# A change to a kernel

A Trainium2 kernel in Tile. Each change is traced through the code before it is run; then its result is given, and at the end why.

## The inputs

From the reference program:

~~~python
D_MODEL = 1024
BATCH = 1
SEQ = 256
DEPTH = 2
N_A_LAYERS = DEPTH // 2
N_B_LAYERS = DEPTH - N_A_LAYERS
D_FF = 2816
D_RNN = 1344
N_LRU_BLOCKS = 16
LRU_BLOCK = D_RNN // N_LRU_BLOCKS
CONV_WIDTH = 4
LRU_C = 8.0
N_HEADS = 16
HEAD_DIM = 64
D_ATTN = N_HEADS * HEAD_DIM
Q_BLOCK = 128
EPS = 1e-6
kernel_name = "yoco_rglru_forgetting_attention_macaron"
_drawn_inputs = setup_inputs
def setup_inputs(seed: int = 0) -> dict:
    key = jax.random.key(seed)
    ks = iter(jax.random.split(key, 40))
    f32 = jnp.float32
    def nrm(shape, fan_in):
        return jax.random.normal(next(ks), shape, f32) * (fan_in ** -0.5)
    def gain(shape):
        return 1.0 + 0.05 * jax.random.normal(next(ks), shape, f32)
    def small(shape):
        return 0.02 * jax.random.normal(next(ks), shape, f32)
    L, NA, NB = DEPTH, N_A_LAYERS, N_B_LAYERS
    x = jax.random.normal(next(ks), (BATCH, SEQ, D_MODEL), f32)
    u = jax.random.uniform(next(ks), (NA, D_RNN), f32, minval=0.9, maxval=0.999)
    a0 = u ** (1.0 / LRU_C)
    rg_lambda = jnp.log(a0) - jnp.log1p(-a0)
    return {
        "x": x,
        "ffn1_pre_g": gain((L, D_MODEL)),
        "ffn1_w_gate": nrm((L, D_MODEL, D_FF), D_MODEL),
        "ffn1_w_up": nrm((L, D_MODEL, D_FF), D_MODEL),
        "ffn1_w_down": nrm((L, D_FF, D_MODEL), D_FF),
        "ffn1_post_g": gain((L, D_MODEL)),
        "mix_pre_g": gain((L, D_MODEL)),
        "mix_post_g": gain((L, D_MODEL)),
        "ffn2_pre_g": gain((L, D_MODEL)),
        "ffn2_w_gate": nrm((L, D_MODEL, D_FF), D_MODEL),
        "ffn2_w_up": nrm((L, D_MODEL, D_FF), D_MODEL),
        "ffn2_w_down": nrm((L, D_FF, D_MODEL), D_FF),
        "ffn2_post_g": gain((L, D_MODEL)),
        "rg_w_in": nrm((NA, D_MODEL, 2 * D_RNN), D_MODEL),
        "rg_conv_w": nrm((NA, CONV_WIDTH, D_RNN), CONV_WIDTH),
        "rg_conv_b": small((NA, D_RNN)),
        "rg_w_a": nrm((NA, N_LRU_BLOCKS, LRU_BLOCK, LRU_BLOCK), LRU_BLOCK),
        "rg_b_a": small((NA, D_RNN)),
        "rg_w_x": nrm((NA, N_LRU_BLOCKS, LRU_BLOCK, LRU_BLOCK), LRU_BLOCK),
        "rg_b_x": small((NA, D_RNN)),
        "rg_lambda": rg_lambda,
        "rg_w_out": nrm((NA, D_RNN, D_MODEL), D_RNN),
        "kv_norm_g": gain((D_MODEL,)),
        "w_kv": nrm((D_MODEL, 2 * D_ATTN), D_MODEL),
        "w_fgate": nrm((D_MODEL, N_HEADS), D_MODEL),
        "b_fgate": jax.random.uniform(next(ks), (N_HEADS,), f32, minval=1.0, maxval=4.0),
        "attn_w_q": nrm((NB, D_MODEL, D_ATTN), D_MODEL),
        "attn_w_o": nrm((NB, D_ATTN, D_MODEL), D_ATTN),
    }
def setup_inputs(seed=0):
    import zlib
    import numpy as np
    out = dict(_drawn_inputs(seed))
    spreads = {}
    factors = {'rg_b_a': 8.0, 'rg_b_x': 8.0}
    for name, (base, spread) in spreads.items():
        noise = np.random.default_rng([zlib.crc32(name.encode()), seed]).standard_normal(out[name].shape)
        drawn = base * np.exp(spread * noise) if base else spread * noise
        out[name] = __import__('jax').numpy.asarray(drawn.astype(out[name].dtype))
    for name, factor in factors.items():
        out[name] = (out[name] * factor).astype(out[name].dtype)
    return out
~~~

## The kernel

This version passes the check below. Parts that the changes do not touch are left out, as marked.

~~~python
import math
from contextlib import ExitStack
import concourse.bass as bass
import concourse.tile as tile
from concourse import mybir
from concourse.masks import make_identity
from concourse._compat import with_exitstack
F32 = mybir.dt.float32
F32R = mybir.dt.float32r
BF16 = mybir.dt.bfloat16
AF = mybir.ActivationFunctionType
ALU = mybir.AluOpType
AX = mybir.AxisListType
P = 128
D = 1024
S = 256
DFF = 2816
DRNN = 1344
BLK = 84
RT = 126
NRT = 11
NH = 16
HD = 64
EPS = 1e-6
RAW = 5
WB = 9
HT = 5
LAG = 7
MID = 4
NEG = -1e30
LOAD = 1.9
LATE = 4.0
SHARE = 0.8
def width(i):
    return RT if i < 10 else BLK
@with_exitstack
def trunk_kernel(ctx: ExitStack, tc: tile.TileContext, A: dict, out: bass.AP):
    nc = tc.nc
    ctx.enter_context(nc.allow_non_contiguous_dma(reason="small blocks of the gate weights"))
    ctx.enter_context(tc.manual_schedule(engines={mybir.EngineType.PE}))
    cpool = ctx.enter_context(tc.tile_pool(name="const", bufs=1))
    wpool = ctx.enter_context(tc.tile_pool(name="w", bufs=1))
    hpool = ctx.enter_context(tc.tile_pool(name="h", bufs=1))
    spool = ctx.enter_context(tc.tile_pool(name="small", bufs=4))
    psum = ctx.enter_context(tc.tile_pool(name="psum", bufs=1, space=bass.MemoryType.PSUM))
    dram = ctx.enter_context(tc.tile_pool(name="dram", bufs=1, space=bass.MemoryType.DRAM))
    uid = [0]
    def nm(s):
        uid[0] += 1
        return f"{s}_{uid[0]}"
    def mmbank():
        return psum.tile([P, 512], F32, tag="mm", name=nm("mm"), bufs=4)
    def gtbank():
        return psum.tile([P, 512], F32, tag="gt", name=nm("gt"), bufs=2)
    def trbank():
        return psum.tile([P, 512], F32, tag="tr", name=nm("tr"), bufs=2)
    pace = {"t": 7.0}
    def tensor_work(n):
        pace["t"] += n * 0.445e-3
    pend = []
    queue = []
    purse = [0.0]
    def defer(n, fn):
        pend.append([n, fn])
    def tick():
        for p in list(pend):
            p[0] -= 1
            if p[0] < 0:
                pend.remove(p)
                p[1]()
        purse[0] = min(purse[0] + SHARE, SHARE)
        if state["p"] >= OPEN:
# ... lines 73 to 77 left out
    def flush(key):
        n = max([i for i, q in enumerate(queue) if q[1] == key], default=-1)
        with tc.high_priority():
            for _ in range(n + 1):
                queue.pop(0)[2]()
    h = [hpool.tile([P, D], F32, tag=f"h{t}", name=f"h{t}") for t in range(2)]
    def load_h(t, a, b, q=nc.sync):
        q.dma_start(h[t][:, a * P:b * P], A["x"][0, t * P:(t + 1) * P, a * P:b * P])
    grow0 = spool.tile([P, 512], F32, tag="junk", name="grow0", bufs=1)[:16, :P]
    nc.scalar.dma_start(grow0, A["ffn1_pre_g"].rearrange("l (k p) -> (l k) p", p=P))
    ident = cpool.tile([P, P], F32, name="ident")
    make_identity(nc, ident)
    identr = cpool.tile([P, P], F32R, name="identr")
    nc.vector.tensor_copy(identr, ident)
    mhalf = cpool.tile([P, 1], F32, name="mhalf")
    nc.gpsimd.memset(mhalf, -0.5)
    warm = cpool.tile([P, 1], F32, name="warm")
    nc.scalar.activation(warm, mhalf, AF.Silu)
    def keep_busy(n):
        ps = trbank()
        for _ in range(n):
            nc.tensor.matmul(ps, nc.const_aps.tensor(1.0, (P, P), BF16), nc.const_aps.tensor(1.0, (P, 512), BF16),
                             start=True, stop=True)
    gT = cpool.tile([P, 56], F32, name="gT")
    def gains_T(rows, n, c):
        tp = trbank()
        nc.tensor.transpose(tp[:, :n], rows, ident[:n, :n])
        nc.vector.tensor_scalar(gT[:, c:c + n], tp[:, :n], 32.0, None, ALU.mult)
    GI = {("ffn1", 0): 0, ("ffn1", 1): 8, ("mix", 0): 16, ("mix", 1): 24,
          ("ffn2", 0): 32, ("ffn2", 1): 40, "kv": 48}
    xhi = hpool.tile([P, 8, S], F32R, name="xhi")
    xlo = hpool.tile([P, 8, S], F32R, name="xlo")
    def main_x(t, k):
        return xhi[:, k, t * P:(t + 1) * P], xlo[:, k, t * P:(t + 1) * P]
    def main_dest(gi, t):
        return (gi, xhi[:, :, t * P:(t + 1) * P], xlo[:, :, t * P:(t + 1) * P])
    class Unit:
        pass
    def new_raw():
        return wpool.tile([P, 1024], F32, tag="raw", name=nm("raw"), bufs=RAW)
    def load_raw(src, parts, n, pieces=1):
        v = new_raw()[:parts, :n]
        if len(src.shape) == 3:
            a, m = src.shape[1] // pieces, n // pieces
            for c in range(pieces):
                nc.sync.dma_start(v[:, c * m:(c + 1) * m].rearrange("p (a b) -> p a b", a=a),
                                  src[:, c * a:(c + 1) * a, :])
        else:
            nc.sync.dma_start(v, src)
        return v
    def split(rawv, parts, n, pieces=1, pin=False):
        u = Unit()
        hi = wpool.tile([P, 1024], F32R, tag="whi", name=nm("whi"), bufs=WB)
        lo = wpool.tile([P, 1024], F32R, tag="wlo", name=nm("wlo"), bufs=WB)
        m = n // pieces
        for c in range(0, n, m):
            up = nc.scalar.activation(hi[:parts, c:c + m], rawv[:, c:c + m], AF.Copy)
            if settled[0] or pin:
                tc.keep_in_program_order(up)
                settled[0] = False
            nc.vector.tensor_tensor(lo[:parts, c:c + m], rawv[:, c:c + m], hi[:parts, c:c + m].bitcast(F32), ALU.subtract)
        u.hi, u.lo = hi[:parts, :n], lo[:parts, :n]
        return u
    def mm3(ps, xh, xl, wh, wl, first, last):
        tensor_work(3 * wh.shape[1])
        nc.tensor.matmul(ps, xh, wh, start=first, stop=False)
        nc.tensor.matmul(ps, xh, wl, start=False, stop=False)
        nc.tensor.matmul(ps, xl, wh, start=False, stop=last)
    def mm3w(ps, wh, wl, xh, xl, first, last):
        tensor_work(3 * xh.shape[1])
        nc.tensor.matmul(ps, wh, xh, start=first, stop=False)
        nc.tensor.matmul(ps, wh, xl, start=False, stop=False)
        nc.tensor.matmul(ps, wl, xh, start=False, stop=last)
    def rstd_of(ss, n, f=1.0, add=nc.gpsimd):
        v = spool.tile([P, 1], F32, tag="nv", name=nm("nv"))
        add.tensor_scalar(v, ss[:, 0:1], ss[:, 1:2] if n == 2 else 0.0, D * EPS * f * f, ALU.add, ALU.add)
        r = spool.tile([P, 1], F32, tag="rstd", name=nm("rstd"), bufs=8)
        nc.gpsimd.tensor_tensor(r, v, mhalf, ALU.pow)
        return r
    def square_sum(src, acc, f=1.0):
        junk = spool.tile([P, D], BF16, tag="junk", name=nm("junk"), bufs=1)
        nc.scalar.activation(junk[:, :src.shape[1]], src, AF.Square, scale=f, accum_out=acc)
    def new_ss():
        return spool.tile([P, 2], F32, tag="ss", name=nm("ss"))
    def to_tp(src, n):
        tp = gtbank()
        for j in range(4):
            nc.tensor.transpose(tp[:, j * P:(j + 1) * P], src[:, n * 512 + j * P:n * 512 + (j + 1) * P], ident)
        return tp
    def x_upper(tp, dest, n):
        gi, xh, xl = dest
        xg = hpool.tile([P, 4, P], F32, tag="t1", name=nm("xg"), bufs=2)
        g = gT[:, gi + 4 * n:gi + 4 * n + 4].unsqueeze(2).to_broadcast([P, 4, P])
        nc.vector.tensor_tensor(xg, tp.rearrange("p (a b) -> p a b", a=4), g, ALU.mult)
        nc.scalar.activation(xh[:, 4 * n:4 * n + 4, :], xg, AF.Copy)
        return xg
    def x_lower(xg, dest, n):
        gi, xh, xl = dest
        nc.vector.tensor_tensor(xl[:, 4 * n:4 * n + 4, :], xg, xh[:, 4 * n:4 * n + 4, :].bitcast(F32), ALU.subtract)
    def to_x(tps, dest):
        with tc.high_priority():
            xg = [x_upper(tps[n], dest, n) for n in range(2)]
            for n in range(2):
                x_lower(xg[n], dest, n)
    def to_x_tiles(tps, dest):
        gi, xh, xl = dest
        def operands(k):
            return tps[k // 4][:, k % 4 * P:(k % 4 + 1) * P], gT[:, gi + k:gi + k + 1]
        with tc.high_priority():
            for k in range(8):
                src, g = operands(k)
                nc.scalar.activation(xh[:, k, :], src, AF.Copy, scale=g)
            for k in range(8):
                src, g = operands(k)
                nc.vector.scalar_tensor_tensor(xl[:, k, :], src, g, xh[:, k, :].bitcast(F32), ALU.mult, ALU.subtract)
    rs = [None, None]
    settled = [False]
    def stat(t):
        ss = new_ss()
        square_sum(h[t], ss[:, 0:1])
        rs[t] = rstd_of(ss, 1)
    def enter(t, dests, pf, gb, half, last=False, normed=False, wait=3):
        f = 1.0 / 16 if half else 1.0 / 32
        ss = new_ss()
        t1 = []
        urgent = tc.high_priority()
        urgent.__enter__()
        for n in range(2):
            square_sum(pf[n], ss[:, n:n + 1], f)
        for n in range(2):
            if n == 1 and last:
                r = rstd_of(ss, 2, f, nc.vector)
            t1.append(hpool.tile([P, 512], F32, tag="t1", name=nm("t1"), bufs=2))
            nc.vector.tensor_tensor(t1[n], pf[n], gb[:, n * 512:(n + 1) * 512], ALU.mult)
        if not last:
            r = rstd_of(ss, 2, f)
        sp, aq = nc.sync, nc.scalar
        pieces = [(n * 512, 512, None) for n in range(2)]
        if last:
            pieces = ([(0, 1024, sp)] if t == 0 else
                      [(0, 256, sp), (256, 256, aq), (512, 256, sp), (768, 256, aq)])
        for c, m, q in pieces:
            hn = h[t][:, c:c + m]
            for a in range(c, c + m, 512):
                n = min(m, 512)
                nc.vector.scalar_tensor_tensor(h[t][:, a:a + n], t1[a // 512][:, a % 512:a % 512 + n], r[:, 0:1],
                                               h[t][:, a:a + n], ALU.mult, ALU.add)
            if last:
# ... lines 226 to 229 left out
        def inputs():
            tps = [to_tp(h[t], n) for n in range(2)]
            for dest in dests:
                to_x(tps, dest)
            stat(t)
        def norm():
            with tc.high_priority():
                normed_x()
        def normed_x():
# ... lines 239 to 243 left out
            for n in range(2):
                hn.append(hpool.tile([P, 512], F32, tag="t1", name=nm("hn"), bufs=2))
                nc.vector.tensor_scalar(hn[n], h[t][:, n * 512:(n + 1) * 512], rs[t][:, 0:1], None, ALU.mult)
            def go():
                tps = []
                for n in range(2):
                    tp = gtbank()
                    for j in range(4):
                        nc.tensor.transpose(tp[:, j * P:(j + 1) * P], hn[n][:, j * P:(j + 1) * P], ident)
                    tps.append(tp)
                to_x_tiles(tps, dests[0])
            defer(6, go)
        if normed:
            norm()
            settled[0] = True
        else:
            defer(wait, inputs)
    def gain_bcast(src):
        gb = hpool.tile([P, D], F32, tag="gb", name=nm("gb"), bufs=1)
        nc.sync.dma_start(gb, src.partition_broadcast(P))
        return gb
    items = []
# ... lines 266 to 268 left out
    OPEN = 4
# ... lines 270 to 274 left out
    def prepare_next(must=False):
        i = state["p"]
        if i >= len(items) or i >= WB and done.get(i - WB, 0) < 2:
            assert not must, i
            return
        if n_q[0] + 3 < i < n_q[0] + 8 and state["a"] < i - near and not must:
            return
        if i not in landed:
            landed[i] = max(landed.get(i - 1, 4.0) + LOAD, pace["t"] if i < RAW else split_at[i - RAW] + LATE)
        if landed[i] > pace["t"] and not must:
            return
# ... lines 286 to 290 left out
    def slot(t, i):
        while state["p"] <= i:
            prepare_next(True)
        items[i][1](t, units[i])
        done[i] = done.get(i, 0) + (1 if t is not None else 2)
        if done[i] == 2:
            units.pop(i)
        tick()
    def run(n, lag_in=LAG, lag_out=LAG):
        s = state["a"]
        while state["b"] < n:
# ... lines 302 to 305 left out
            if a < n and a - b < lag:
                slot(0, a)
                state["a"] += 1
            else:
                slot(1, b)
                state["b"] += 1
    def proj_items(w, c0, nn, get_x, post, nk=8):
        kper = min(1024 // nn, 4)
        acc = {}
        for k0 in range(0, nk, kper):
            kn = min(kper, nk - k0)
            def fetch(k0=k0, kn=kn, pieces=1):
                return load_raw(w[k0 * P:(k0 + kn) * P, c0:c0 + nn].rearrange("(k p) n -> p k n", p=P), P, kn * nn, pieces)
            def prep(fetch=fetch, kn=kn):
                return split(fetch(), P, kn * nn)
# ... lines 321 to 333 left out
            if len(items) < OPEN:
                first_loads.append(fetch)
            items.append((prep, work))
    def pair_items(wa, wb, c0, nn, get_x, post):
        acc = {}
        for k0 in range(0, 8, 2):
            def prep(k0=k0):
                raw = new_raw()
                v = raw.rearrange("p (k s n) -> p k s n", k=2, s=2)
                for s, w in enumerate((wa, wb)):
                    nc.sync.dma_start(v[:, :, s, :], w[k0 * P:(k0 + 2) * P, c0:c0 + nn].rearrange("(k p) n -> p k n", p=P))
                return split(raw, P, 1024)
            def work(t, u, k0=k0):
                if k0 == 0:
                    acc[t] = mmbank()
                for j in range(2):
                    k = k0 + j
                    mm3(acc[t], *get_x(t, k), u.hi[:, j * 512:(j + 1) * 512], u.lo[:, j * 512:(j + 1) * 512], k == 0, k == 7)
                if k0 == 6:
                    post(t, acc[t][:, :nn], acc[t][:, nn:2 * nn])
            items.append((prep, work))
    def row_items(w, widths, get_x, post, rows=2, rows0=2, late=False):
        acc = {}
        kept = [[], []]
        nk = len(widths)
        r0 = 0
        for k, kp in enumerate(widths):
            def prep(kp=kp, r0=r0, k=k):
                return split(load_raw(w[r0:r0 + kp, :], kp, D), kp, D, pin=late and k > 3)
            def work(t, u, k=k):
                if k == 0:
                    acc[t] = [mmbank(), mmbank()]
                m = rows if t == 1 else rows0
                if k >= nk - m:
                    kept[t].append((k, u))
                    if k < nk - 1:
                        return
                    todo = [(kk, uu, n) for n in range(2) for (kk, uu) in kept[t]]
                else:
                    todo = [(k, u, n) for n in range(2)]
                for (kk, uu, n) in todo:
                    mm3(acc[t][n], *get_x(t, kk), uu.hi[:, n * 512:(n + 1) * 512], uu.lo[:, n * 512:(n + 1) * 512],
                        kk == 0, kk == nk - 1)
                if k == nk - 1:
                    post(t, acc[t])
            items.append((prep, work))
            r0 += kp
    def ahead(i, fn):
        prep, work = items[i]
        def both():
            fn()
            return prep()
        items[i] = (both, work)
    def ffn_items(pool_of, wg, wu, wd, post_g, next_dests, last=False, normed=False):
        hid = {}
        sil = {}
        box = {}
        def hid_tiles(t):
            if t not in hid:
                hid[t] = (pool_of().tile([P, 22, P], F32R, tag=f"hhi{t}", name=nm("hhi"), bufs=1),
                          pool_of().tile([P, 22, P], F32R, tag=f"hlo{t}", name=nm("hlo"), bufs=1))
            return hid[t]
        def post_gate(c0, nn):
            def f(t, ps):
                s = pool_of().tile([P, 512], F32, tag="sil", name=nm("sil"), bufs=2)
                nc.scalar.activation(s[:, :nn], ps, AF.Silu, scale=rs[t][:, 0:1])
                sil[t] = s
            return f
        def post_up(c0, nn):
            alone = nn < 512
            made = []
            def f(t, ps):
                hh, hl = hid_tiles(t)
                s = sil[t][:, :nn]
                pr = pool_of().tile([P, 512], F32, tag="prod", name=nm("prod"), bufs=2)
                nc.vector.scalar_tensor_tensor(pr[:, :nn], ps, rs[t][:, 0:1], s, ALU.mult, ALU.mult)
                if alone:
                    moved = pool_of().tile([P, 512], F32R, tag="sil", name=nm("prr"), bufs=2)
                else:
                    moved = hpool.tile([P, 512], F32R, tag="t1", name=nm("prr"), bufs=2)
                nc.sync.dma_start(moved[:, :nn].bitcast(F32), pr[:, :nn])
                made.append((moved, hh, hl))
                if alone or t == 1:
                    todo = list(made)
                    made.clear()
                    defer(HT, lambda: [hidden_T(*m) for m in todo])
            def hidden_T(moved, hh, hl):
                tp = trbank()
                for j in range(nn // P):
                    nc.tensor.transpose(tp[:, j * P:(j + 1) * P].bitcast(F32R), moved[:, j * P:(j + 1) * P], identr)
                k0 = c0 // P
                hv = hh[:, k0:k0 + nn // P, :].rearrange("p a b -> p (a b)")
                lv = hl[:, k0:k0 + nn // P, :].rearrange("p a b -> p (a b)")
                nc.scalar.activation(hv, tp[:, :nn], AF.Copy)
                nc.vector.tensor_tensor(lv, tp[:, :nn], hv.bitcast(F32), ALU.subtract)
            return f
        i0 = len(items)
        for i in range(5):
            proj_items(wg, i * 512, 512, main_x, post_gate(i * 512, 512))
            proj_items(wu, i * 512, 512, main_x, post_up(i * 512, 512))
        last_up = post_up(2560, 256)
        def post_both(t, pg, pu):
            post_gate(2560, 256)(t, pg)
            last_up(t, pu)
        pair_items(wg, wu, 2560, 256, main_x, post_both)
        def load_gb():
            box["gb"] = gain_bcast(post_g)
        ahead(i0 + 24, load_gb)
        def post_down(t, accs):
            enter(t, next_dests(t), accs, box["gb"], True, last, normed)
        row_items(wd, [P] * 22, lambda t, k: (hid[t][0][:, k, :], hid[t][1][:, k, :]), post_down, 4 if last else 2)
        return i0
    def std_dests(gi):
        return lambda t: [main_dest(gi, t)]
    pools = {}
    def open_pool(key, name):
        cm = tc.tile_pool(name=name, bufs=1, reuse_waits="tile")
        pools[key] = cm.__enter__()
        return cm
    def other_gains():
        grow = spool.tile([P, 512], F32, tag="junk", name="grow", bufs=1)[:40, :P]
        for i, name in enumerate(("mix_pre_g", "ffn2_pre_g")):
            nc.gpsimd.dma_start(grow[16 * i:16 * i + 16, :], A[name].rearrange("l (k p) -> (l k) p", p=P))
        nc.gpsimd.dma_start(grow[32:40, :], A["kv_norm_g"].rearrange("(k p) -> k p", p=P))
        defer(5, lambda: gains_T(grow, 40, 16))
    def log1p_into(dst, e, pool, shape, tag):
        d = pool.tile(shape, F32, name=nm(tag))
        s = pool.tile(shape, F32, name=nm(tag))
        q = pool.tile(shape, F32, name=nm(tag))
        w = pool.tile(shape, F32, name=nm(tag))
        nc.vector.tensor_scalar(d, e, 2.0, None, ALU.add)
        nc.vector.reciprocal(d, d)
        nc.vector.tensor_tensor(s, e, d, ALU.mult)
        nc.vector.tensor_tensor(q, s, s, ALU.mult)
        nc.vector.tensor_scalar(w, q, 1.0 / 17.0, None, ALU.mult)
        for c in (15, 13, 11, 9, 7, 5, 3):
            nc.vector.scalar_tensor_tensor(w, w, 1.0 / c, q, ALU.add, ALU.mult)
        nc.vector.scalar_tensor_tensor(w, w, 1.0, s, ALU.add, ALU.mult)
        nc.vector.tensor_scalar(dst, w, 2.0, None, ALU.mult)
    rw_cm = tc.tile_pool(name="rgw", bufs=1)
    rw = rw_cm.__enter__()
    NP = 8 * NRT
    prow = rw.tile([NP, RT], F32, name="prow")
    par = rw.tile([RT, NP], F32, name="par")
    hb = rw.tile([RT, 2 * NRT], F32, name="hb")
    la = rw.tile([RT, NRT], F32, name="la")
    ex = rw.tile([RT, NRT], F32, name="ex")
    sp = rw.tile([RT, NRT], F32, name="sp")
    sp2 = rw.tile([RT, NRT], F32, name="sp2")
    sp4 = rw.tile([RT, NRT], F32, name="sp4")
    def rg_params_load():
        nc.gpsimd.memset(prow, 0.0)
        rows = [A["rg_conv_w"][0, i] for i in range(4)] + [A[n][0] for n in ("rg_conv_b", "rg_b_a", "rg_b_x", "rg_lambda")]
        for i, r in enumerate(rows):
            nc.gpsimd.dma_start(prow[i * NRT:i * NRT + 10, :], r[:10 * RT].rearrange("(t p) -> t p", p=RT))
            nc.gpsimd.dma_start(prow[i * NRT + 10:i * NRT + 11, :BLK], r[10 * RT:].rearrange("(t p) -> t p", p=BLK))
    def rg_params():
        tp = trbank()
        nc.tensor.transpose(tp[:RT, :NP], prow, ident[:NP, :NP])
        nc.vector.tensor_copy(par, tp[:RT, :NP])
        nc.vector.tensor_scalar(hb, par[:, 5 * NRT:7 * NRT], 0.5, None, ALU.mult)
        lam = par[:, 7 * NRT:8 * NRT]
        nc.scalar.activation(la, lam, AF.Abs)
        nc.scalar.activation(ex, la, AF.Exp, scale=-1.0)
        def rest():
            log1p_into(sp, ex, rw, [RT, NRT], "lp")
            nc.vector.tensor_scalar(la, lam, -1.0, 0.0, ALU.mult, ALU.max)
            nc.vector.tensor_tensor(sp, sp, la, ALU.add)
            nc.vector.tensor_scalar(sp2, sp, 2.0, None, ALU.mult)
            nc.vector.tensor_scalar(sp4, sp, -4.0, None, ALU.mult)
        defer(1, rest)
    gw = {}
    fcm = open_pool("f", "ffn_a")
    ffn_items(lambda: pools["f"], A["ffn1_w_gate"][0], A["ffn1_w_up"][0], A["ffn1_w_down"][0], A["ffn1_post_g"][0],
              std_dests(GI[("mix", 0)]), normed=True)
    n_ffn1 = len(items)
    GCOLS = [(0, 512), (512, 512), (1024, DRNN - 1024)]
    rg = {}
    def w_in(c0, n, k0, kn):
        return A["rg_w_in"][0, k0 * P:(k0 + kn) * P, c0:c0 + n].rearrange("(k p) n -> p k n", p=P)
    gacc = {}
    toks = {}
    plain = []
    xcs, tt, th, yy = {}, {}, {}, {}
    def add_gate_unit(g, k0, kn):
        c0, nn = GCOLS[g]
        def prep():
            return split(load_raw(w_in(c0, nn, k0, kn), P, kn * nn), P, kn * nn)
        def work(t, u):
            if k0 == 0:
# ... lines 524 to 528 left out
            if k0 + kn == 8:
                if t not in toks:
                    toks[t] = pools["r"].tile([P, DRNN], F32, name=f"tok{t}")
                tok = toks[t][:, c0:c0 + nn]
                if (g, t) == (0, 0):
                    nc.scalar.activation(tok, ps, AF.Gelu_apprx_tanh)
                else:
                    nc.scalar.activation(tok, ps, AF.Copy)
                    plain.append(tok)
        rg[f"g{sum(n[0] == 'g' and n[1] != 'w' for n in rg)}"] = len(items)
        items.append((prep, work))
    def tiles_of(p):
        return [2 * p, 2 * p + 1] if p < 5 else [10]
    def pw(p):
        return RT if p < 5 else BLK
    def add_rec_units(p):
        tl = tiles_of(p)
        n = sum(width(i) for i in tl)
        c0 = DRNN + tl[0] * RT
        ks = [(0, 4), (4, 4)] if p < 5 else [(0, 8)]
        got = []
        for (k0, kn) in ks:
            def prep(k0=k0, kn=kn):
                return split(load_raw(w_in(c0, n, k0, kn), P, kn * n), P, kn * n)
            def work(t, u, k0=k0, kn=kn):
                got.append(u)
                if k0 + kn < 8:
                    return
                ps = mmbank()
                for j, i in enumerate(tl):
                    w = width(i)
                    for k in range(8):
                        uu, kk = got[k // kn], k % kn
                        o = kk * n + j * RT
                        mm3w(ps[:w, j * S:(j + 1) * S], uu.hi[:, o:o + w], uu.lo[:, o:o + w], xhi[:, k, :], xlo[:, k, :],
                             k == 0, k == 7)
                        if k == 3 or k == 7 and j == 0:
                            tick()
                conv(p, ps)
            rg[f"r{p}{'ab'[k0 // 4]}"] = len(items)
            items.append((prep, work))
    def conv(p, ps):
        tl, w = tiles_of(p), pw(p)
        if p >= 4:
            flush(("y", (p - 4) // 2))
        xc = pools["r"].tile([RT, 2, S], F32, tag="xc", name=nm("xc"), bufs=4)
# ... lines 575 to 578 left out
        def taps(j, i):
            for k in (2, 1, 0):
                s = 3 - k
                nc.vector.scalar_tensor_tensor(xc[:w, j, s:], ps[:w, j * S:(j + 1) * S - s],
                                               par[:w, k * NRT + i:k * NRT + i + 1], xc[:w, j, s:], ALU.mult, ALU.add)
        first = [(1.25, ("c", p), lambda j=j, i=i: taps(j, i)) for j, i in enumerate(tl)]
        n = max([i for i, q in enumerate(queue) if q[1][0] == "c"], default=-1)
        queue[n + 1:n + 1] = first
    def gw_unit(p):
        tl, w = tiles_of(p), pw(p)
        m = len(tl)
        n = m * RT if m == 2 else BLK
        box = {}
        def prep():
            v = box["w"] = rw.tile([P, 1024], F32, tag="gy", name=nm("gw"), bufs=6)[:w, :2 * m * n]
            nc.gpsimd.memset(v, 0.0)
            for g, name in enumerate(("rg_w_a", "rg_w_x")):
                src = A[name][0]
                o = g * m * n
                if m == 1:
                    nc.sync.dma_start(v[:, o:o + BLK], src[15])
                    continue
                nc.sync.dma_start(v[0:84, o:o + 84], src[3 * p])
                nc.sync.dma_start(v[84:126, o + 84:o + 168], src[3 * p + 1, 0:42, :])
                nc.sync.dma_start(v[0:42, o + n + 84:o + n + 168], src[3 * p + 1, 42:84, :])
                nc.sync.dma_start(v[42:126, o + n + 168:o + n + 252], src[3 * p + 2])
        def work():
            wv, xc = box["w"], xcs[p]
# ... lines 607 to 610 left out
            def gate(g, j, k, rows, start, stop):
                o = g * m * n + k * n + j * RT
                nc.tensor.matmul(ps[j][:w, g * S:(g + 1) * S], wv[rows, o:o + w], xc[rows, k, :], start=start, stop=stop,
                                 skip_group_check=True)
            for g in range(2):
                for j in range(m):
                    gate(g, j, j, slice(0, w), g == 0, m == 1)
            tick()
            if m == 2:
                for g in range(2):
                    gate(g, 0, 1, slice(0, 64), False, True)
                    gate(g, 1, 0, slice(64, w), False, True)
            th[p] = [pools["r"].tile([RT, 2, S], F32, tag=f"th{g}", name=nm("th"), bufs=3) for g in range(2)]
            for g in range(2):
# ... lines 625 to 631 left out
    def after_gates(p):
# ... lines 633 to 636 left out
        def zz():
            if p % 2 == 0:
                tt[p // 2] = pools["r"].tile([RT, 4, S], F32, tag="tt", name=nm("tt"), bufs=3)
            t_ = box["t"] = tt[p // 2][:, 2 * (p % 2):2 * (p % 2) + 2, :]
            for (dst, f, c) in ((t_, AF.Tanh, sp2), (th[p][0], AF.Exp, sp4)):
                for j, i in enumerate(tl):
                    nc.scalar.activation(dst[:w, j, :], th[p][0][:w, j, :], f, bias=c[:w, i:i + 1], scale=c[:w, i:i + 1])
            nc.vector.scalar_tensor_tensor(xc, b, 1.0, xc, ALU.add, ALU.mult)
        def newton():
            nc.vector.tensor_scalar(z, z, 0.5, 0.5, ALU.mult, ALU.add)
            nc.vector.scalar_tensor_tensor(b, box["t"][:w, :m, :], 1.0, z, ALU.add, ALU.mult)
        def newton2():
            nc.vector.scalar_tensor_tensor(b, b, 2.0, z, ALU.subtract, ALU.mult)
            nc.vector.tensor_scalar(z, b, -2.0, -1.0, ALU.mult, ALU.add)
        s = m / 2
# ... lines 652 to 654 left out
    def batch(g):
        pairs = [p for p in (2 * g, 2 * g + 1)]
        tps, ys = {}, {}
        def roots():
            for (a, b, w) in parts_of(g):
                v = tt[g][:w, a:b, :]
                nc.scalar.activation(v, v, AF.Sqrt)
            while plain:
                v = plain.pop(0)
                tc.keep_in_program_order(nc.scalar.activation(v, v, AF.Gelu_apprx_tanh))
        def u_of(p):
            w, m = pw(p), len(tiles_of(p))
            v = tt[g][:w, 2 * (p % 2):2 * (p % 2) + m, :]
            nc.vector.scalar_tensor_tensor(v, th[p][1][:w, :m, :], -1.0, v, ALU.mult, ALU.mult)
            nc.vector.tensor_tensor(v, v, xcs[p][:w, :m, :], ALU.mult)
        def scan(p, j):
            w = pw(p)
            v = tt[g][:w, 2 * (p % 2) + j, :]
            nc.vector.tensor_tensor_scan(v, th[p][0][:w, j, :], v, 0.0, ALU.mult, ALU.add)
        def gate_T(t):
            tok = toks[t][:, 4 * g * RT:]
            tp = tps[t] = trbank()
            for j in range(len(pairs) * 2 if g < 2 else 3):
                w = width(4 * g + j)
                nc.tensor.transpose(tp[:w, j * P:(j + 1) * P], tok[:, j * RT:j * RT + w], ident)
        def product(t):
            y = ys[t] = pools["r"].tile([RT, 4, P], F32, tag="y", name=nm("y"), bufs=2)
            if t == 0:
                yy[g] = [rw.tile([P, 1024], F32R, tag="gy", name=nm("y"), bufs=6).rearrange("p (t a b) -> p t a b", t=2, a=4)
                         for _ in range(2)]
            for (a, b, w) in parts_of(g):
                tp = tps[t][:w, a * P:b * P].rearrange("p (a b) -> p a b", a=b - a)
                nc.vector.tensor_tensor(y[:w, a:b, :], tp, tt[g][:w, a:b, t * P:(t + 1) * P], ALU.mult)
                nc.scalar.activation(yy[g][0][:w, t, a:b, :], y[:w, a:b, :], AF.Copy)
        def low(t):
            yh, yl = yy[g]
            for (a, b, w) in parts_of(g):
                nc.vector.tensor_tensor(yl[:w, t, a:b, :], ys[t][:w, a:b, :], yh[:w, t, a:b, :].bitcast(F32), ALU.subtract)
        key = ("y", g)
        q = [(0.0, key, roots)]
        for p in pairs:
            s = len(tiles_of(p)) / 2
            q.append((1.3 * s, key, lambda p=p: u_of(p)))
            q += [(0.72, key, lambda p=p, j=j: scan(p, j)) for j in range(len(tiles_of(p)))]
        q.append((0.0, key, lambda: (gate_T(0), gate_T(1))))
        for t in range(2):
            q.append((0.7, key, lambda t=t: product(t)))
        for t in range(2):
            q.append((0.7, key, lambda t=t: low(t)))
        queue.extend(q)
    def parts_of(g):
        return [(0, 4, RT)] if g < 2 else [(0, 2, RT), (2, 3, BLK)]
    for g in range(2):
        for k0 in range(0, 8, 2):
# ... lines 709 to 711 left out
    for k0 in (0, 3, 6):
# ... lines 713 to 718 left out
    RG_ORDER = ("0g0 0g1 0g2 0g3 0g4 0g5 0g6 0g7 1g0 1g1 r0 1g2 r1 gw0 1g3 1g4 r2 gw1 1g5 1g6 r3 gw2 1g7 "
                "0g8 0g9 0g10 r4 gw3 r5 1g8 gw4 1g9 1g10 gw5").split()
    OUT_ORDER = [0] * 8 + [1] * 6 + [0] * 3 + [1] * 5
    gbox = {}
    def load_gb(key, src):
        def f():
            gbox[key] = gain_bcast(src)
        return f
    def get_yy(t, k):
        flush(("y", k // 4))
        w = width(k)
        return [v[:w, t, k % 4, :] for v in yy[k // 4]]
    row_items(A["rg_w_out"][0], [width(i) for i in range(NRT)], get_yy,
              lambda t, accs: enter(t, [main_dest(GI[("ffn2", 0)], t)], accs, gbox["mix0"], False))
    ahead(n_rg, load_gb("mix0", A["mix_post_g"][0]))
    n_wout = len(items)
    kv = {}
    zx = [None, None]
    def dests_l1(t):
        if t == 0:
            for i, s in enumerate(("hhi0", "hlo0")):
                z = pools["f"].tile([P, 22, P], F32R, tag=s, name=nm("z" + s[1:3]), bufs=1)
                zx[i] = z[:, :16, :].rearrange("p (k t) b -> p k t b", t=2)
        return [main_dest(GI[("ffn1", 1)], t), (GI["kv"], zx[0][:, :, t, :], zx[1][:, :, t, :])]
    ffn_items(lambda: pools["f"], A["ffn2_w_gate"][0], A["ffn2_w_up"][0], A["ffn2_w_down"][0], A["ffn2_post_g"][0], dests_l1)
    n_ffn2 = len(items)
    def kv_tiles():
        lp = ctx.enter_context(tc.tile_pool(name="kv", bufs=1, reuse_waits="tile"))
        kv["kT"] = lp.tile([P, NH // 2, S], F32, name="kT")
        kv["v"] = [lp.tile([P, D], F32, name=f"v{t}") for t in range(2)]
        kv["lf"] = [lp.tile([P, NH + 8], F32, name=f"lf{t}")[:, :NH] for t in range(2)]
        kv["cq"] = [lp.tile([P, NH], F32, name=f"cq{t}") for t in range(2)]
        kv["bfb"] = lp.tile([P, NH], F32, name="bfb")
        kv["triu"] = lp.tile([P, P], F32, name="triu")
        kv["one"] = lp.tile([P, 32], F32, name="one")[:, :1]
        kv["bias0"] = lp.tile([P, NH, P], F32, name="bias0")
        kv["rows"] = dram.tile([NH, S], F32, name="crows")
        kv["roots"] = dram.tile([1, S], F32, name="roots")
        kv["bias1"] = dram.tile([P, NH, S], F32, name="bias1d")
    def kv_constants():
        keep = tc.keep_in_program_order
        triu = kv["triu"]
        keep(nc.gpsimd.dma_start(kv["bfb"], A["b_fgate"].partition_broadcast(P)))
        keep(nc.gpsimd.memset(triu, 1.0))
        keep(nc.gpsimd.affine_select(out=triu, in_=triu, compare_op=ALU.is_ge, fill=0.0, base=0,
                                     pattern=[[1, P]], channel_multiplier=-1))
        keep(nc.gpsimd.memset(kv["one"], 1.0))
    def only_earlier(v):
        tc.keep_in_program_order(
            nc.gpsimd.affine_select(out=v, in_=v, compare_op=ALU.is_ge, fill=NEG, base=0,
                                    pattern=[[0, 4], [-1, P]], channel_multiplier=1))
    def key_rows(v, h0, nh, k):
        tc.keep_in_program_order(nc.gpsimd.dma_start(v, kv["rows"][h0:h0 + nh, k * P:(k + 1) * P].partition_broadcast(P)))
    parts_of_bias = {}
    def bias_rows(i):
        def f():
            if i == 0:
                key_rows(kv["bias1"][:, :, :P], 0, NH, 0)
            v = parts_of_bias[i] = pools["f"].tile([P, 512], F32, tag="sil", name=nm("bp"), bufs=2).rearrange(
                "p (a b) -> p a b", a=4)
            key_rows(v, 4 * i, 4, 1)
        return f
    def bias_part(i):
        def f():
            v = parts_of_bias.pop(i)
            only_earlier(v)
            tc.keep_in_program_order(nc.gpsimd.dma_start(kv["bias1"][:, 4 * i:4 * i + 4, P:], v))
        return f
    def att_rows():
        tc.keep_in_program_order(nc.scalar.activation(warm, mhalf, AF.Exp))
        tc.keep_in_program_order(nc.gpsimd.dma_start(att["bias1"], kv["bias1"]))
    def heads_T(ps, t, n, scale, dst):
        tok = pools["a"].tile([P, 512], F32, tag="pT", name=nm("htok"), bufs=4)
        with tc.high_priority():
            nc.vector.tensor_scalar(tok, ps, rs[t][:, 0:1], scale, ALU.mult, ALU.mult)
        def turn():
            tp = trbank()
            for j in range(4):
                nc.tensor.transpose(tp[:, j * P:(j + 1) * P], tok[:, j * P:(j + 1) * P], ident)
            with tc.high_priority():
                nc.scalar.activation(dst[:, 4 * n:4 * n + 4, :], tp.rearrange("p (a b) -> p a b", a=4), AF.Copy)
        defer(2, turn)
    def root_rows():
        rows = kv["roots"]
        for t in range(2):
            nc.gpsimd.dma_start(rows[:, t * P:(t + 1) * P].rearrange("o s -> s o"), rs[t])
        kv["rb"] = pools["f"].tile([P, 512], F32, tag="prod", name="rb", bufs=2)[:, :S]
        nc.gpsimd.dma_start(kv["rb"].unsqueeze(1), rows.partition_broadcast(P))
    def key_items(g):
        c0 = g * 256
        acc = []
        for k0 in (0, 4):
            def prep(k0=k0):
                return split(load_raw(A["w_kv"][k0 * P:(k0 + 4) * P, c0:c0 + 256].rearrange("(k p) n -> p k n", p=P),
                                      P, 1024), P, 1024)
            def work(t, u, k0=k0):
                if t == 0:
                    return
                if k0 == 0:
                    acc.append(mmbank())
                ps = acc[0]
                for kk in range(4):
                    k = k0 + kk
                    xh, xl = (zx[i][:, k, :, :].rearrange("p a b -> p (a b)") for i in range(2))
                    for j in range(2):
# ... lines 824 to 826 left out
                        for i, (w, x) in enumerate(((wh, xh), (wh, xl), (wl, xh))):
                            nc.tensor.matmul(ps[:, j * S:(j + 1) * S], w, x, start=k == 0 and j == 0 and i == 0,
                                             stop=k == 7 and i == 2, skip_group_check=True)
                if k0 == 4:
                    with tc.high_priority():
                        nc.vector.tensor_tensor(kv["kT"][:, 2 * g:2 * g + 2, :], ps.rearrange("p (a b) -> p a b", a=2),
                                                kv["rb"].unsqueeze(1).to_broadcast([P, 2, S]), ALU.mult)
            items.append((prep, work))
    def post_f(t, ps):
        fp = pools["f"]
        z = fp.tile([P, NH], F32, tag="z", name=nm("z"), bufs=2)
        az = fp.tile([P, NH], F32, tag="az", name=nm("az"), bufs=2)
        lp = fp.tile([P, NH], F32, tag="lp", name=nm("lp"), bufs=2)
# ... lines 840 to 842 left out
        def rest():
            log1p_into(lp, az, fp, [P, NH], "l1")
            nc.vector.tensor_scalar(lp, lp, math.log(2.0), None, ALU.subtract)
            nc.vector.tensor_scalar(z, z, 0.0, -1.0, ALU.min, ALU.mult)
            nc.vector.tensor_tensor(kv["lf"][t], z, lp, ALU.subtract)
            defer(15, lambda: running(t))
        rest()
    def running(t):
        pc, pq = gtbank(), gtbank()
        one = kv["one"].to_broadcast([P, P])
        if t == 1:
            nc.tensor.matmul(pc[:NH, :P], kv["lf"][0], one, start=True, stop=False)
        nc.tensor.matmul(pc[:NH, :P], kv["lf"][t], kv["triu"], start=t == 0, stop=True)
        if t == 1:
            nc.tensor.matmul(pq[:, :NH], one, kv["lf"][0], start=True, stop=False)
        nc.tensor.matmul(pq[:, :NH], kv["triu"], kv["lf"][t], start=t == 0, stop=True)
        ct = pools["f"].tile([NH, P], F32, name=f"c{t}")
        nc.vector.tensor_copy(ct, pc[:NH, :P])
        nc.vector.tensor_copy(kv["cq"][t], pq[:, :NH])
        nc.gpsimd.dma_start(kv["rows"][:, t * P:(t + 1) * P], ct)
        if t == 0:
            for h0 in range(0, NH, 4):
                v = kv["bias0"][:, h0:h0 + 4, :]
                key_rows(v, h0, 4, 0)
                defer(30 + h0, lambda v=v: only_earlier(v))
    def z_x(t, k):
        return zx[0][:, k, t, :], zx[1][:, k, t, :]
    VCOLS = [(0, 344), (344, 340), (684, 340)]
    def v_items(c0, n, extra):
        nn = n + extra
        acc = {}
        for k0 in range(0, 8, 2):
            def prep(k0=k0):
                raw = new_raw()
                v = raw[:, :2 * nn].rearrange("p (k n) -> p k n", k=2)
                rows = slice(k0 * P, (k0 + 2) * P)
                nc.sync.dma_start(v[:, :, :n], A["w_kv"][rows, D + c0:D + c0 + n].rearrange("(k p) n -> p k n", p=P))
                if extra:
                    nc.sync.dma_start(v[:, :, n:], A["w_fgate"][rows, :].rearrange("(k p) n -> p k n", p=P))
                return split(raw[:, :2 * nn], P, 2 * nn)
# ... lines 883 to 896 left out
    for i, (c0, n) in enumerate(VCOLS):
# ... lines 898 to 909 left out
    def att_tiles():
        ap = pools["a"]
        att["q"] = [ap.tile([P, NH // 2, P], F32, name=f"qT{t}") for t in range(2)]
        att["bias1"] = ap.tile([P, NH, S], F32, name="bias1")
        att["oh"] = [ap.tile([P, 8, P], F32R, name=f"oh{t}") for t in range(2)]
        att["ol"] = [ap.tile([P, 8, P], F32R, name=f"ol{t}") for t in range(2)]
    def attention(t):
# ... lines 917 to 922 left out
        G = NH // per
        def logits(hg):
# ... lines 925 to 928 left out
            def logit(hd):
                j = (hd - h0) // 2
                return ps[hd % 2][:, j * w:(j + 1) * w]
# ... lines 932 to 935 left out
            if h0 % 8 == 0:
                box["sm"] = spool.tile([P, 8], F32, tag="sm", name=nm("sm"))
            for g in (hg, hg + 1):
                hds = range(g * per, (g + 1) * per)
                mx = spool.tile([P, 8], F32, tag="mx", name=nm("mx"))
                pe = ap.tile([P, per, w], F32, tag="pe", name=nm("pe"), bufs=3)
# ... lines 942 to 952 left out
        def norm(hg):
            pe, sm = box["pe", hg], box["s", hg]
            nc.vector.reciprocal(sm, sm)
            nc.vector.tensor_tensor(pe, pe, sm.unsqueeze(2).to_broadcast([P, per, nk * P]), ALU.mult)
        def turn(hg):
            tp = trbank()
            pev = box["pe", hg].rearrange("p a b -> p (a b)")
            for j in range(4):
                nc.tensor.transpose(tp[:, j * P:(j + 1) * P], pev[:, j * P:(j + 1) * P], ident)
            pT = box["pT", hg] = ap.tile([P, 4, P], F32, tag="pT", name=nm("pT"), bufs=4)
            nc.scalar.activation(pT.rearrange("p a b -> p (a b)"), tp, AF.Copy)
# ... lines 964 to 981 left out
    def post_q(n):
        return lambda t, ps: heads_T(ps, t, n, HD ** -0.5, att["q"][t])
# ... lines 984 to 986 left out
    row_items(A["attn_w_o"][0], [P] * 8, lambda t, k: (att["oh"][t][:, k, :], att["ol"][t][:, k, :]),
              lambda t, accs: enter(t, [main_dest(GI[("ffn2", 1)], t)], accs, gbox["mix1"], False, wait=4),
              rows0=1, late=True)
    ahead(n_q[0] + 2, load_gb("mix1", A["mix_post_g"][1]))
# ... lines 991 to 993 left out
    ATT_ORDER = ("0 0 0 0 0 0 0 l0 0 1 n0 l0 1 1 t0 n0 1 l0 v0 1 t0 n0 l0 1 v0 n0 1 t0 l1 1 v0 t0 n1 l1 0 v0 "
                 "n1 l1 t1 0 n1 l1 t1 0 n1 l1 v1 v1 t1 0 n1 l1 t1 0 n1 l1 v1 v1 t1 0 n1 l1 t1 0 n1 v1 v1 0 t1 1 "
                 "t1 v1 1 v1 1 1 1 1 1 1")
    def half(t, i):
        slot(t, i)
        state["ab"[t]] = i + 1
    begin = tc.manual_schedule()
    begin.__enter__()
    raws = [new_raw() for _ in range(OPEN)]
    def load_w(i, a, b, q=nc.sync):
        q.dma_start(raws[i][:, a * 512:b * 512].rearrange("p (k n) -> p k n", k=b - a),
                          A["ffn1_w_gate"][0, (2 * i + a) * P:(2 * i + b) * P, :512].rearrange("(k p) n -> p k n", p=P))
# ... lines 1006 to 1018 left out
    parts = [[wpool.tile([P, 1024], F32R, tag=s, name=nm(s), bufs=WB) for s in ("whi", "wlo")] for _ in range(OPEN)]
    def w_up(i, a, b, dve=False):
        c = slice(a * 512, b * 512)
        if dve:
            nc.vector.tensor_copy(parts[i][0][:, c], raws[i][:, c])
        else:
            nc.scalar.activation(parts[i][0][:, c], raws[i][:, c], AF.Copy)
    def w_lo(i, a, b):
        c = slice(a * 512, b * 512)
        nc.vector.tensor_tensor(parts[i][1][:, c], raws[i][:, c], parts[i][0][:, c].bitcast(F32), ALU.subtract)
    tps = {}
    def turn(t, a, b, bank):
        for k in range(a, b):
            tps[t, k] = bank[:, (k - a) * P:(k - a + 1) * P]
            nc.tensor.transpose(tps[t, k], h[t][:, k * P:(k + 1) * P], ident)
    def x_up(t, a, b):
        for k in range(a, b):
            nc.scalar.activation(xhi[:, k, t * P:(t + 1) * P], tps[t, k], AF.Copy,
                                 scale=gT[:, k:k + 1])
    def x_lo(t, a, b):
        for k in range(a, b):
            nc.vector.scalar_tensor_tensor(xlo[:, k, t * P:(t + 1) * P], tps[t, k],
                                           gT[:, k:k + 1], xhi[:, k, t * P:(t + 1) * P].bitcast(F32),
                                           ALU.mult, ALU.subtract)
    def products(t, i, order):
        for c in order.split():
            j = int(c[0])
            k = 2 * i + j
            tensor_work(512)
            nc.tensor.matmul(first_acc[t], main_x(t, k)[c[2] == "l"], parts[i][c[1] == "l"][:, j * 512:(j + 1) * 512],
                             start=k == 0 and c[1:] == "uu", stop=k == 7 and c == order.split()[-1])
# ... lines 1050 to 1173 left out
_INS = ['x', 'ffn1_pre_g', 'ffn1_w_gate', 'ffn1_w_up', 'ffn1_w_down', 'ffn1_post_g', 'mix_pre_g', 'mix_post_g',
# ... lines 1175 to 1177 left out
_OUTS = [((1, 256, 1024), 'float32')]
def kernel(**inputs):
# ... lines 1180 to 1186 left out
    for name in _INS:
        a = _np.ascontiguousarray(inputs[name])
        arrays[f"in_{name}_dram"] = a
        args[name] = nc.dram_tensor(f"in_{name}_dram", a.shape, _mybir.dt.from_np(a.dtype), kind="ExternalInput").ap()
    outs = []
    for i, (shape, dtype) in enumerate(_OUTS):
        dt = _mybir.dt.from_np(_np.dtype(dtype))
        outs.append(nc.dram_tensor(f"out_{i}_dram", shape, dt, kind="ExternalOutput").ap())
# ... lines 1195 to 1200 left out
~~~

## The check

Each version is built for the chip and then run in the instruction-level simulator with its race detector on. The run must end, and the outputs must be finite and agree with the reference within bounds. A version can fail by a data race, a semaphore race, a deadlock, NaN or inf, wrong values, a read of memory that it has not written, or a refusal by the build. The simulator fills memory that was never written with NaN and refuses most reads of bytes that still belong to an earlier tile. Tile gives a tile its slot at its first write; tiles of one tag take their slots in the order in which the code first writes them, while other ready work may be reordered; a deadlock over slots is found when the kernel is built.

## Change 1, to the kernel above

~~~diff
--- before.py
+++ after.py
@@ -8,6 +8,7 @@
 F32 = mybir.dt.float32
 F32R = mybir.dt.float32r
 BF16 = mybir.dt.bfloat16
+U16 = mybir.dt.uint16
 AF = mybir.ActivationFunctionType
 ALU = mybir.AluOpType
 AX = mybir.AxisListType
@@ -24,7 +25,6 @@
 EPS = 1e-6
 RAW = 5
 WB = 9
-HT = 5
 LAG = 7
 MID = 4
 NEG = -1e30
@@ -400,32 +400,30 @@
                 sil[t] = s
             return f
         def post_up(c0, nn):
-            alone = nn < 512
-            made = []
             def f(t, ps):
                 hh, hl = hid_tiles(t)
                 s = sil[t][:, :nn]
                 pr = pool_of().tile([P, 512], F32, tag="prod", name=nm("prod"), bufs=2)
                 nc.vector.scalar_tensor_tensor(pr[:, :nn], ps, rs[t][:, 0:1], s, ALU.mult, ALU.mult)
-                if alone:
-                    moved = pool_of().tile([P, 512], F32R, tag="sil", name=nm("prr"), bufs=2)
-                else:
-                    moved = hpool.tile([P, 512], F32R, tag="t1", name=nm("prr"), bufs=2)
-                nc.sync.dma_start(moved[:, :nn].bitcast(F32), pr[:, :nn])
-                made.append((moved, hh, hl))
-                if alone or t == 1:
-                    todo = list(made)
-                    made.clear()
-                    defer(HT, lambda: [hidden_T(*m) for m in todo])
-            def hidden_T(moved, hh, hl):
-                tp = trbank()
-                for j in range(nn // P):
-                    nc.tensor.transpose(tp[:, j * P:(j + 1) * P].bitcast(F32R), moved[:, j * P:(j + 1) * P], identr)
-                k0 = c0 // P
-                hv = hh[:, k0:k0 + nn // P, :].rearrange("p a b -> p (a b)")
-                lv = hl[:, k0:k0 + nn // P, :].rearrange("p a b -> p (a b)")
-                nc.scalar.activation(hv, tp[:, :nn], AF.Copy)
-                nc.vector.tensor_tensor(lv, tp[:, :nn], hv.bitcast(F32), ALU.subtract)
+                halves = hpool.tile([P, 512], F32, tag="t1", name=nm("pl"), bufs=2).bitcast(U16)[:, :2 * nn]
+                turned = pr.bitcast(U16)[:, :2 * nn].rearrange("p (a b) -> p a b", b=P)
+                nc.gpsimd.tensor_copy(halves.rearrange("p (h f) -> p h f", h=2),
+                                      pr[:, :nn].bitcast(U16).rearrange("p (f h) -> p h f", h=2))
+                defer(1, lambda: hidden_T(halves, turned, hh, hl))
+            def hidden_T(halves, turned, hh, hl):
+                m, k0 = nn // P, c0 // P
+                nc.sync.dma_start(turned, halves, transpose=True)
+                hv = hh[:, k0:k0 + m, :].rearrange("p a b -> p (a b)")
+                lv = hl[:, k0:k0 + m, :].rearrange("p a b -> p (a b)")
+                def join():
+                    nc.gpsimd.tensor_copy(halves.rearrange("p (f h) -> p h f", h=2),
+                                          turned.rearrange("p (h a) b -> p h (a b)", h=2))
+                def parts():
+                    x = halves.bitcast(F32)
+                    nc.scalar.activation(hv, x, AF.Copy)
+                    nc.vector.tensor_tensor(lv, x, hv.bitcast(F32), ALU.subtract)
+                defer(3, join)
+                defer(6, parts)
             return f
         i0 = len(items)
         for i in range(5):
~~~

### Trace

**Step 1. The hunks.**
- Hunk 1 adds `U16 = mybir.dt.uint16`.
- Hunk 2 removes `HT = 5`, whose one printed use was the `defer(HT, ...)` in `post_up`.
- Hunk 3 rewrites `post_up`. The product `pr` (tag `prod`, bufs 2) stays. `moved` (tags `sil` and `t1`), `made`, the PE transposes, `trbank()` and `identr` leave. `halves` (tag `t1`, bufs 2, 2048 bytes per partition) enters, `turned` is a 16-bit view of `pr`, and three callbacks follow: a DMA transpose on the sync queue, `join` on GpSimd, and `parts` on ScalarE and VectorE.

**Step 2. Are the index maps right?** Take nn = 512.
- The first copy has destination `halves.rearrange("p (h f) -> p h f", h=2)`, so `halves[b, h*512 + f]` is half h of `pr[b, f]`. The source view `"p (f h) -> p h f"` splits each 4-byte word. Both are [128, 2, 512].
- `turned` is `"p (a b) -> p a b", b=P`, that is [128, 8, 128]. A transpose by 128-column blocks gives `turned[p, a, b] = halves[b, a*128 + p]`.
- With a = 4h + j this is half h of `pr[b, j*128 + p]`.
- `join` reads `"p (h a) b -> p h (a b)"`, [128, 2, 512], with f = j*128 + b, and writes `halves[p, 2f + h]`.
- As float32, `halves[p, j*128 + b]` is then `pr[b, j*128 + p]`.
- The destination `hh[:, k0:k0 + m, :]` flattened has column j*128 + b for feature block k0 + j and token b, the layout of the old PE transposes.

First trip: c0 = 0, k0 = 0. Middle: c0 = 1024, k0 = 8. Fifth: c0 = 2048, k0 = 16, m = 4, blocks 16 to 19.

Last: c0 = 2560, nn = 256, m = 2, k0 = 20. There `halves` is 512 u16, `turned` is [128, 4, 128], and a = 2h + j. All 22 blocks are written.

**Step 3. Do the halves survive the copies?** Both GpSimd copies are u16 to u16. Even through float32 arithmetic, an integer up to 65535 is exact below 2^24. The words come back bit for bit, and the same half index h is used for splitting and joining, so byte order cancels.

**Step 4. Is the transpose legal?** `nc.sync.dma_start(turned, halves, transpose=True)` is issued from SP. The Trainium skill's DMA page asks for HWDGE, an SBUF destination, a 2-byte dtype, a partition dim in multiples of 16 and 32-byte alignment. Here the queue is SP, `pr` is in SBUF, the elements are u16, there are 128 partitions, and both tiles are whole padded allocations viewed from offset 0.

The page names bf16 and fp16 beside "2-byte"; uint16 has the same width, but whether the builder admits it, and a three-dimensional destination for a two-dimensional source, is not shown by any printed line. That remains a residual risk and not a finding.

**Step 5. Can two transposes corrupt each other?** The same page warns of transposes from different descriptor streams in flight together. All the printed transposing DMAs are on `nc.sync`, one stream, and Tile serialises different transposing streams in any case. Ordinary loads beside them need nothing.

**Step 6. Does the DMA write `pr` while something still reads it?** The accesses in code order are:
- VectorE writes `pr`, then GpSimd reads `pr` and writes `halves`;
- the DMA reads `halves` and writes `turned`, which is the bytes of `pr`;
- GpSimd reads `turned` and writes `halves`;
- ScalarE and VectorE read `halves`.

Each link shares a tile with the one before, so Tile adds a wait for each. The Pool page's warning about consecutive Pool instructions concerns reads of partitions written by another core. Here the DMA stands between the two copies, and its semaphore is waited for.

**Step 7. Does the deferral keep the emission order?** `tick` decrements each counter and fires below zero, iterating over `list(pend)`. `defer(1, ...)` fires on the second tick. From inside it, `defer(3, join)` and `defer(6, parts)` are appended and are not in the current copy, so they fire four and seven ticks later. `join` therefore precedes `parts`, about six and nine ticks after the product.

The closures bind `halves`, `turned`, `hh` and `hl` per call of `f` and per call of `hidden_T`; nothing is rebound late.

**Step 8. Can the slots cycle?** A projection of 512 columns has kper = 2, hence four items, and gate plus up make eight. A tile row thus reaches an up-projection post every eight of its own items, about sixteen ticks when both rows alternate. With a lag of seven items the posts fall near ticks 0, 13, 16 and 29 (`run` is partly left out, so this is approximate).
- `prod` and `t1` each take one slot per post, with two slots. The third post at 16 needs the first post's `pr`, last read by `join` near 6, and its `halves`, last read by `parts` near 9.
- The fourth post at 29 needs the second's, finished near 22.

In this list every last reader is emitted before the new first write. The old code held `moved` of row 0 until after row 1's post plus HT, which was longer.

**Step 9. The narrow last block.** `halves` now takes `t1` where the old code took `sil`. The pair item is index 43 of the block; for row 0 the last down item is index 65, where `enter` takes two `t1` tiles. Twenty-two row items lie between, against about nine ticks. At row 1's pair post, row 0 is near down item 7 and still far from `enter`. No `t1` holder from `enter` and no `halves` wait on each other. The `sil` tag only loses users, so `bias_rows` is not pressed harder.

**Step 10. Is the hidden state written before the down matmuls read it?** Blocks 20 and 21 are emitted about nine ticks after item 43. They are read at item 65, since `rows` keeps the last two or four products back. Blocks 16 to 19 come from item 39. The first reads, k = 0 at item 44, concern item 7. All writes are emitted first.

**Step 11. Removed PE work.** The PE is scheduled manually; dropping transposes and `tr` banks removes waiters only. Other users of `trbank`, such as `heads_T`, `gate_T` and `rg_params`, keep their order. `identr` stays defined and is written without a printed reader, which is harmless.

**Step 12. New operands.** GpSimd touches only SBUF. ScalarE writes F32R into `hv` from SBUF float32 by `AF.Copy`, so the rounding for float32r is still made there; VectorE subtracts `hv.bitcast(F32)` into F32R `lv`, as with PSUM before. Both inputs start at partition 0, the same quadrant. For nn = 256, `halves.bitcast(F32)` gives 256 columns, matching `hv`'s 2 × 128.

**Step 13. Space.** `t1` and `prod` keep their sizes, and no new tag appears.

**Step 14. Weighing.** No race, stale read or slot cycle was found, and the map is exact for nn = 512 and 256. The riskiest new access is the DMA transpose writing over `pr`; it is closed by its dependency on the GpSimd copy through `halves` and by the block layout `"p (a b) -> p a b", b=P`. What remains is the builder's acceptance of the u16 three-dimensional form and an unseen use of `HT`. The forecast is that the version passes.

Verdict before the run: it passes the check (chance of passing: 75 in 100).

### Result

The version passed the check. It also gave the right result on a Trainium2 chip.

## Why change 1 passed

A near version deadlocked:

~~~text
DeadlockException: Deadlock detected!
Tile gb_441_2413 (needed by I-2414, InstDMACopy from kernel.py::263) is waiting for a slot of tag 'gb' of pool 'h' (bufs=1); all of that tag's slots are held by gb_124_648.
Tile pt_241_1230 (needed by I-1253, InstDmaTransposeAnt from kernel.py::416) is waiting for a slot of tag 't1' of pool 'h' (bufs=2); all of that tag's slots are held by pl_240_1229, pl_247_1248.
Tile raw_344_1749 (needed by I-1750, InstDMACopy from kernel.py::123) is waiting for a slot of tag 'raw' of pool 'w' (bufs=5); all of that tag's slots are held by raw_327_1663, raw_330_1675, raw_333_1687, raw_336_1699, raw_339_1711.
[cut]
~~~

From that version to this one:

~~~diff
--- before.py
+++ after.py
@@ -407,6 +407,5 @@
                 nc.vector.scalar_tensor_tensor(pr[:, :nn], ps, rs[t][:, 0:1], s, ALU.mult, ALU.mult)
                 halves = hpool.tile([P, 512], F32, tag="t1", name=nm("pl"), bufs=2).bitcast(U16)[:, :2 * nn]
-                turned = hpool.tile([P, 512], F32, tag="t1", name=nm("pt"), bufs=2).bitcast(U16)[:, :2 * nn]
-                turned = turned.rearrange("p (a b) -> p a b", b=P)
+                turned = pr.bitcast(U16)[:, :2 * nn].rearrange("p (a b) -> p a b", b=P)
                 nc.gpsimd.tensor_copy(halves.rearrange("p (h f) -> p h f", h=2),
                                       pr[:, :nn].bitcast(U16).rearrange("p (f h) -> p h f", h=2))
@@ -418,8 +417,8 @@
                 lv = hl[:, k0:k0 + m, :].rearrange("p a b -> p (a b)")
                 def join():
-                    nc.gpsimd.tensor_copy(lv.bitcast(U16).rearrange("p (f h) -> p h f", h=2),
+                    nc.gpsimd.tensor_copy(halves.rearrange("p (f h) -> p h f", h=2),
                                           turned.rearrange("p (h a) b -> p h (a b)", h=2))
                 def parts():
-                    x = lv.bitcast(F32)
+                    x = halves.bitcast(F32)
                     nc.scalar.activation(hv, x, AF.Copy)
                     nc.vector.tensor_tensor(lv, x, hv.bitcast(F32), ALU.subtract)
~~~

The place that could break is the two-slot tag `t1`. Each product now takes one `t1` tile, `halves`, and the transpose writes back into the product's own buffer: `turned = pr.bitcast(U16)[:, :2 * nn].rearrange("p (a b) -> p a b", b=P)`. That is safe because the DMA reads `halves`, which GpSimd filled from `pr`, so the write to `pr` is ordered behind that read; `join` then refills `halves` from `turned`.

The near version took a second `t1` tile, `pt`, first written only by the deferred transpose. Its message shows the result: `pt_241_1230` waits for `t1`, whose two slots are held by `pl_240_1229` and `pl_247_1248`. The next product's `halves` was first written before the earlier product's transpose, so it got the second slot. `pl_240` is, by its neighbouring number, likely the very tile that this transpose reads, so it cannot be released before it; `pl_247`'s own transpose comes later. The waits for `gb` and `raw` likely follow from this stall.

The deciding rule, a slot at first write and in code order within a tag, comes from the checker's description; the message shows its effect. With `turned` in `pr`, no deferred callback in `post_up` asks for a slot of `t1` or `prod`; the first `parts` of each row still makes the first write of that row's `hhi` and `hlo` tiles.

The trace in hindsight. The forecast rested on step 8, which has every last reader of `t1` and `prod` in its list emitted before the write that reuses its slot. Its ticks are approximate, resting on left-out `run` and `proj_items`. Its list, "near ticks 0, 13, 16 and 29", leaves out the pair item's posts. The near version's message shows `pl_247` written before a transpose that `defer(1, ...)` fires on the second tick after `pl_240`'s product, so two products fell closer together than any two in that list. It also missed the sturdier fact that the callbacks request no `t1` or `prod` slot.

Step 9 miscounts in one place. With eight items per pass of the five-pass loop, the pair items are 40 to 43 and the 22 down items 44 to 65, so its indices 43 and 65 hold; but "Twenty-two row items lie between" counts the last one itself: 21 lie between.

The pass settles step 4's doubt for this builder, simulator and chip: uint16 and the three-dimensional destination are accepted. It also settles step 14's unseen use of `HT`.

To carry over. When a deferred step first writes a tile of a small-`bufs` tag, check whether a later trip's earlier-emitted tile of that tag can take the last slot while its own source holds the other; reusing a dead buffer whose reads are ordered avoids the request.
